# A change to a kernel

A Trainium2 kernel in raw Bass. Each change is traced through the code before it is run; then its result is given, and at the end why.

## The inputs

From the reference program:

~~~python
D_MODEL = 1024
BATCH = 1
SEQ = 512
DEPTH = 1
HEAD_DIM = 64
NSA_HEADS = D_MODEL // (2 * HEAD_DIM)
NSA_KV_GROUPS = max(1, NSA_HEADS // 4)
NSA_HPG = NSA_HEADS // NSA_KV_GROUPS
NSA_CMP_LEN = 32
NSA_CMP_STRIDE = 16
NSA_CMP_HID = 128
NSA_SEL_BLOCK = 64
NSA_SEL_TOP = 16
NSA_WINDOW = 512
NSA_Q_CHUNK = 64
MOBA_HEADS = D_MODEL // (2 * HEAD_DIM)
MOBA_BLOCK = 256
MOBA_TOP = 3
MOBA_Q_CHUNK = 32
N_EXPERTS = 32
TOP_K = 4
D_FF = 1024
SWIGLU_LIMIT = 7.0
SWIGLU_ALPHA = 1.702
MOE_BLOCK = 128
EPS = 1e-6
NEG = -1e30
FORCE_SCORE = 1e4
NSA_W = NSA_HEADS * HEAD_DIM
NSA_KV_W = NSA_KV_GROUPS * HEAD_DIM
MOBA_W = MOBA_HEADS * HEAD_DIM
MIX_W = NSA_W + MOBA_W
IN_WIDTHS = (NSA_W, NSA_KV_W, NSA_KV_W, NSA_KV_W, NSA_KV_W, NSA_KV_W, NSA_KV_W,
             3 * NSA_HEADS, MOBA_W, MOBA_W, MOBA_W)
IN_W = sum(IN_WIDTHS)
_gather_blocks = jax.vmap(jax.vmap(lambda blocks, idx: blocks[idx]))
MIX_WIDTH = D_MODEL
DA_HEADS = 4
DA_QK_DIM = 64
DA_V_DIM = 2 * DA_QK_DIM
def setup_inputs(seed=0):
    out = dict(first_inputs(seed))
    for name, value in second_inputs(seed + 1).items():
        if name != "x":
            out[name + "_2"] = value
    return out
def setup_inputs(seed=0):
    import zlib
    import numpy as np
    out = dict(_drawn_inputs(seed))
    spreads = {}
    factors = {'ada_b': 3.011,
     'ln1_g': 8.0,
     'ln2_g': 4.075,
     'nsa_q_gain': 8.0,
     'nsa_k_gain': 8.0,
     'nsa_cmp_pos': 3.671,
     'moba_q_gain': 8.0,
     'moba_k_gain': 8.0,
     'router_b': 4.09,
     'exp_b1': 8.0,
     'exp_b2': 8.0,
     'norm_w_2': 3.894,
     'q_norm_w_2': 8.0,
     'k_norm_w_2': 8.0,
     'lambda_q1_2': 8.0,
     'lambda_k1_2': 8.0,
     'lambda_q2_2': 5.86,
     'lambda_k2_2': 4.655,
     'subln_w_2': 8.0}
    for name, (base, spread) in spreads.items():
        noise = np.random.default_rng([zlib.crc32(name.encode()), seed]).standard_normal(out[name].shape)
        drawn = base * np.exp(spread * noise) if base else spread * noise
        out[name] = jnp.asarray(drawn.astype(out[name].dtype))
    for name, factor in factors.items():
        out[name] = (out[name] * factor).astype(out[name].dtype)
    return out
~~~

## The kernel

This version passes the check below. Parts that the changes do not touch are left out, as marked.

~~~python
from contextlib import ExitStack
import concourse.bass as bass
from concourse import mybir
F32 = mybir.dt.float32
I32 = mybir.dt.int32
U32 = mybir.dt.uint32
ALU = mybir.AluOpType
ACT = mybir.ActivationFunctionType
X = mybir.AxisListType.X
P = 128
S = 512
D = 1024
NT = S // P
ND = D // P
EPS = 1e-6
NEG = 1e30
HD = 64
HEADS = 8
CMP_N = 32
CMP_L, CMP_STRIDE = 32, 16
NEXP, TOPK, FF = 32, 4, 1024
CAP = 128
QUAD = 32
# ... lines 24 to 30 stand in the diff
LAMBDA_INIT = 0.2
def chunk_plan():
# ... lines 33 to 40 left out
    at, before = FIRST_SLOT, {}
    for name, part, n in plan:
        before[name, part] = at
# ... lines 44 to 46 left out
    after = [("w_in_2", i, 1) for i in range(14)] + [("w_out_2", i, 1) for i in range(4)]
    at = moe + SLOTS * NEXP
    for name, part, n in after:
        before[name, part] = at
# ... lines 51 to 57 stand in the diff
            if quads[at] == size:
# ... lines 59 to 61 left out
def two_block_layer(nc, x, vec_rows_in, misc_in, ada_w, w_in, nsa_cmp_pos, nsa_cmp_w1, nsa_cmp_w2, w_out, router_w,
                    exp_w1, exp_b1, exp_w2, exp_b2, w_in_2, w_out_2, out):
# ... lines 64 to 72 stand in the diff
        def sem(name):
            return ctx.enter_context(nc.semaphore(name))
        bank = [ctx.enter_context(nc.psum_tensor(f"bank{i}", [P, 512], F32)) for i in range(8)]
        ring = sb("ring", [P, SLOTS, 8, SW])
# ... lines 77 to 79 left out
        ident = sb("ident", [P, P])
# ... lines 81 to 83 left out
        iota_c = sb("iota_c", [P, P])
# ... lines 85 to 89 left out
        def room(at, shape, parts=P):
            n = 1
            for s in shape:
                n *= s
            assert at + n <= ARENA, (at, shape)
            ap = arena[0:parts, at:at + n]
            if len(shape) == 1:
                return ap
            if len(shape) == 2:
                return ap.rearrange("p (a b) -> p a b", b=shape[1])
            return ap.rearrange("p (a b c) -> p a b c", b=shape[1], c=shape[2])
# ... lines 101 to 103 left out
        OM = 8192
# ... lines 105 to 107 left out
        BI = OM + 4096
# ... lines 109 to 111 left out
        WK = BI + 4096
# ... lines 113 to 132 left out
        gate_w = room(OM + 2048, [8, 24])
        kv_turned = [room(OM, [S]), room(OM + 512, [S])]
# ... lines 135 to 149 stand in the diff
        gates = room(6656, [NT, NEXP])
# ... lines 151 to 162 left out
        ret_s = [work, qkT[:, 4:8, :]]
# ... lines 164 to 175 stand in the diff
        key_row, key_col = room(WK + 672, [NEXP], NEXP), sb("key_col", [NEXP, 1])
        rank_col, cnt_col, order_c = sb("rank_col", [NEXP, 1]), sb("cnt_col", [NEXP, 1]), sb("order_c", [P, 1])
# ... lines 178 to 183 left out
        src_i = sb("src_i", [P, 1], U32)
# ... lines 185 to 201 left out
        junk = small[:, junk_c:junk_c + 1]
# ... lines 203 to 225 left out
        s_done, s_bias, s_exp, t_done, t_ok, o_done, o_acc = (
            sem(n) for n in ("s_done", "s_bias", "s_exp", "t_done", "t_ok", "o_done", "o_acc"))
# ... lines 228 to 232 left out
        class BlockSignals:
# ... lines 234 to 241 stand in the diff
        w1_used, w2_used = sem("w1_used"), sem("w2_used")
# ... lines 243 to 245 left out
        waited_sp, waited_pe, waited_dve, waited_pool = (sem("waited_" + n) for n in ("sp", "pe", "dve", "pool"))
        exp_ok, over_done, over_in = sem("exp_ok"), sem("over_done"), sem("over_in")
        y_in = [sem(f"y_in{i}") for i in range(NT)]
        y_zero, turned = sem("y_zero"), sem("turned")
        y_used = sem("y_used")
        b2_t, b2_ok = sem("b2_t"), sem("b2_ok")
        hot_last_ok, y_last_ok, last_t, last_ok = (sem(n) for n in ("hot_last_ok", "y_last_ok", "last_t", "last_ok"))
# ... lines 253 to 277 left out
        def t_job(name, part, col, dst, g=None, scale=None):
            return dict(kind="T", name=name, part=part, col=col, dst=dst,
                        how="norm" if g is not None else "plain", g=g, scale=scale)
        def v_job(name, part, col, width, i0, dst, how="plain"):
# ... lines 282 to 306 left out
        at = norms = rs = 0
# ... lines 308 to 406 left out
        def act_project(act, link, jobs, after={}):
# ... lines 408 to 424 left out
        def dve_project(dve, link, jobs, after={}):
            for j in jobs:
# ... lines 427 to 429 left out
                        ins = dve.tensor_scalar(j["dst"], job_z(j), j["scale"], None, ALU.mult)
                    else:
                        ins = dve.tensor_copy(j["dst"], job_z(j))
                else:
                    dve.wait_ge(z_r, j["r_at"] + 1)
                    if j["how"] == "norm":
                        g = gain[:, j["g"]:j["g"] + 1]
                        refine_root_of(dve, link, job_r(j), mean_bank(j)[:, :], 1.0, sq[j["norm_at"] % 2])
                        ins = dve.scalar_tensor_tensor(out=j["dst"], in0=job_z(j), scalar=g, in1=job_r(j),
                                                       op0=ALU.mult, op1=ALU.mult)
                    elif j["how"] == "silu":
                        ins = dve.tensor_tensor(j["dst"], job_z(j), job_r(j), ALU.mult)
                    else:
                        ins = dve.tensor_copy(j["dst"], job_r(j))
                ins.then_inc(z_free, 1)
                if j["at"] in after:
# ... lines 446 to 462 stand in the diff
                    bias=bias8[:, h, S - P * (i + 1):S], blocks=i + 1,
                    over=None, dst=omix[:, i, 512 + HD * h:512 + HD * h + HD], add=False))
# ... lines 465 to 471 left out
        at = 0
        for steps in (nsa_steps, moba_steps, da_steps):
            for st in steps:
                st["at"] = at
                if steps is not da_steps:
                    st["p"] = (*biased, p_nsa if steps is nsa_steps else p_moba)[at % 3]
                at += 1
# ... lines 479 to 490 stand in the diff
                if st is steps[0] and banks_free:
# ... lines 492 to 498 left out
            def values(st):
# ... lines 500 to 503 left out
                for b in range(st["blocks"]):
                    mm = pe.matmul(bank[6 + n % 2][:, 0:P], probT[n % 2][:, b * P:(b + 1) * P], st["v"](b),
# ... lines 506 to 513 stand in the diff
                    values(steps[n - 3])
        def act_attend(act, steps):
            def copy(st):
# ... lines 517 to 521 left out
                act.activation(probT[n % 2][:, 0:w], bank[3 + n % 3][:, 0:w], ACT.Copy).then_inc(t_ok, 1)
# ... lines 523 to 539 left out
        def modulate_part(dve, m):
# ... lines 541 to 546 left out
            else:
                dve.wait_ge(ada_done, m)
                ins = dve.scalar_tensor_tensor(out=ada_sum[ch], in0=w, scalar=s, in1=ada_sum[ch],
# ... lines 550 to 554 left out
        def dve_attend(dve, link, steps, beside=False):
# ... lines 556 to 561 left out
                    link(dve.tensor_tensor(c, st["over"], c, ALU.mult))
# ... lines 563 to 566 left out
                    ins = dve.scalar_tensor_tensor(out=st["dst"], in0=bank[6 + n % 2][:, st["v0"]:st["v0"] + st["vw"]], scalar=c,
                                                   in1=st["dst"], op0=ALU.mult, op1=ALU.add)
                else:
                    ins = dve.tensor_scalar(st["dst"], bank[6 + n % 2][:, st["v0"]:st["v0"] + st["vw"]], c, None, ALU.mult)
# ... lines 571 to 586 left out
            def scores(st):
                for m in range(2):
                    n = O_MOBA + 2 * (st["at"] - O_MOBA) + m
                    if n >= O_MOBA + 4:
                        pe.wait_ge(s_bias, n - 3)
                    pe.matmul(bank[n % 4][:, :], st["q"][m], st["k"][m], start=True, stop=True).then_inc(s_done, 1)
# ... lines 593 to 647 left out
                dve.tensor_copy(st["dst"], bank[6 + st["at"] % 2][:, 0:P]).then_inc(o_acc, 1)
# ... lines 649 to 735 left out
        def _(sp):
            def rows(ap):
                return ap.rearrange("(k p) n -> p k n", p=P)
            def load(name, part, n, m):
# ... lines 740 to 766 left out
                else:
                    src, c0 = {"kv_cmp": (w_in, 512), "kv_slc": (w_in, 768), "kv_win": (w_in, 1024),
                               "q_moba": (w_in, 1304), "k_moba": (w_in, 1816), "v_moba": (w_in, 2328),
                               "w_out": (w_out, 0), "w_in_2": (w_in_2, 0), "w_out_2": (w_out_2, 0)}[name]
                    c0 += SW * part
                    sp.dma_start(dst, rows(src[0])[:, :, c0:c0 + SW]).then_inc(landed[slot(n)], 16)
# ... lines 773 to 779 stand in the diff
                             w1_rows[:, k, bass.ds(e, 1), :].rearrange("p e n -> p (e n)")).then_inc(signal, 16)
            def second_rows(e, q, signal):
                sp.dma_start(ring[:, 8 + q, :, :].rearrange("p a b -> p (a b)"),
                             w2_rows[:, q, bass.ds(e, 1), :, :].rearrange("p e j n -> p (e j n)")).then_inc(signal, 16)
# ... lines 784 to 827 left out
        def _(pool):
            count = [0]
            def link(ins):
                count[0] += 1
                ins.then_inc(pool_c, 1)
                pool.wait_ge(pool_c, count[0])
            pool.memset(ones[:, :], 1.0).then_inc(consts, 1)
            link(pool.memset(ident[:, :], 0.0))
            pool.affine_select(out=ident[:, :], in_=ident[:, :], compare_op=ALU.not_equal, fill=1.0, base=0,
                               pattern=[[-1, P]], channel_multiplier=1).then_inc(consts, 1)
            link(pool.memset(head_mean[:, :], 0.0))
            for a in range(2):
                pool.memset(head_mean[HD * a:HD * a + HD, HD * a:HD * a + HD], 1.0 / HD).then_inc(consts, 1)
            pool.wait_ge(consts, 4)
            pool.affine_select(out=before_tok[:, :], in_=ones[:, :], compare_op=ALU.is_gt, fill=0.0, base=0,
                               pattern=[[1, P]], channel_multiplier=-1).then_inc(consts, 1)
            pool.iota(iota_c[:, :], pattern=[[1, P]], base=0, channel_multiplier=0,
# ... lines 845 to 851 stand in the diff
            pool.memset(eps, EPS).then_inc(consts, 1)
            pool.iota(work[:, 0, :], pattern=[[-1, S]], base=S - P, channel_multiplier=1,
                      allow_small_or_imprecise_dtypes=True).then_inc(dist_ok, 1)
            for h in range(HEADS):
                pool.wait_ge(scaled_ok, h + 1)
                pool.affine_select(out=bias8[:, h, :], in_=bias8[:, h, :], compare_op=ALU.is_ge, fill=NEG,
                                   base=S - P, pattern=[[-1, S]], channel_multiplier=1).then_inc(bias_ok, 1)
# ... lines 859 to 880 left out
            for n in range(NEXP):
                link(pool.memset(rank_at[:, n:n + 1], float(RANK_AT[n])))
# ... lines 883 to 897 stand in the diff
                pool.sem_inc(waited_pool, 1)
# ... lines 899 to 913 stand in the diff
            pool.wait_ge(h2_out, 16 * NT)
            fetch(main, 1, QUADS[0])
            pool.wait_ge(main.xt, 2)
            fetch(main, 2, QUADS[1])
            for n in range(NEXP + 1):
                if n + 2 < NEXP:
# ... lines 920 to 932 stand in the diff
# ... lines 933 to 937 left out
        def _(act):
            count = [0]
            def link(ins):
                count[0] += 1
                ins.then_inc(ac, 1)
                act.wait_ge(ac, count[0])
# ... lines 944 to 999 left out
            act.activation(posmT, bank[3][0:NEXP, :], ACT.Copy).then_inc(turned_ok, 1)
            def rows_in(sg, n, to, quads):
                rows = QUAD * quads
# ... lines 1003 to 1007 left out
# ... lines 1008 to 1028 stand in the diff
                    gates_of(main, n + 1, QUADS[n])
                if n >= 1:
                    if n < NEXP:
                        if n >= 2:
                            act.wait_ge(main.free, n - 1)
# ... lines 1034 to 1042 stand in the diff
            with act.If(extra > 0):
# ... lines 1044 to 1050 stand in the diff
                act.dma_start(y_rows[i], y_dram[P * i:P * (i + 1), :]).then_inc(y_in[i], 16)
# ... lines 1052 to 1085 left out
        def _(pe):
# ... lines 1087 to 1208 left out
            def indices(sg, n, route_at, quads):
                rows = QUAD * quads
                pe.wait_ge(sg.hot, n)
                for i in range(NT):
                    mm = pe.matmul(bank[4][0:rows, 0:4], onehot[:, i, 0:rows], route_at[:, i, :], start=(i == 0),
# ... lines 1214 to 1225 stand in the diff
                for a in halves:
                    for k in range(4):
# ... lines 1228 to 1239 stand in the diff
                    w = ring[:, k, :, :].rearrange("p a b -> p (a b)").rearrange("p (h n) -> p h n", h=2)
# ... lines 1241 to 1246 left out
                        mm.then_inc(w1_used, 1)
# ... lines 1248 to 1265 stand in the diff
            FILLS = [fill_of(MOE0 + s) for s in range(SLOTS)]
# ... lines 1267 to 1289 left out
            for n in range(NEXP + 1):
                def wait_slot(s):
                    pe.wait_ge(landed[s], 16 * ((n if s < 8 else n - 1) + FILLS[s]))
# ... lines 1293 to 1302 stand in the diff
                        if n + 1 < NEXP:
                            if n == 0:
                                pe.wait_ge(main.dst, 1)
                                pe.wait_ge(main.meta, 2)
# ... lines 1307 to 1315 stand in the diff
                    if n >= 1:
# ... lines 1317 to 1327 stand in the diff
                    pe.matmul(bank[7][:, :], b2_keep[:, P * t:P * (t + 1)], gatesT, start=True, stop=True)\
                      .then_inc(b2_t, 1)
                if n >= 1:
                    if n + 1 < NEXP:
# ... lines 1332 to 1349 stand in the diff
            extra = pe.value_load(extra_i[0:1, 0:1], min_val=0, max_val=31)
            with pe.If(extra > 0):
                with pe.Fori(0, extra) as o:
                    indices(over, o + 1, route_o, 4)
                    spread(over, o + 1, 4)
                    turn_rows(over, o * 16 + 16, 4)
# ... lines 1356 to 1366 stand in the diff
                for t in range(ND):
# ... lines 1368 to 1402 left out
        def _(dve):
            count = [0]
            def link(ins):
                count[0] += 1
                ins.then_inc(dv, 1)
                dve.wait_ge(dv, count[0])
            def bc(ap, shape):
                return ap.to_broadcast(shape)
# ... lines 1411 to 1530 left out
            dve_attend(dve, link, moba_steps)
# ... lines 1532 to 1542 stand in the diff
            dve.wait_ge(lam_in, 16)
# ... lines 1544 to 1579 left out
            def settle(sg, ins):
                if sg is main:
                    link(ins)
                else:
                    dve.drain()
            def who(sg, base, at, rows):
                dve.tensor_tensor(onehot[:, :, 0:rows], bc(base.unsqueeze(1), [P, NT, rows]), bc(at, [P, NT, rows]),
                                  ALU.is_equal).then_inc(sg.hot, 1)
            def who_at(n):
                rows = QUAD * QUADS[n]
# ... lines 1590 to 1607 stand in the diff
                                         bc(b1_one.unsqueeze(2), [P, 16, QUAD])))
            def swiglu(sg, n, quads):
                for g in range(quads):
                    ins = dve.tensor_tensor(u_in[:, g, :], bank[g][:, :], b1_rows, ALU.add)
                ins.then_inc(sg.u_in, 1)
                dve.wait_ge(sg.u_in, n)
                dve.tensor_scalar(g_t[:, 0:quads, :], u_in[:, 0:quads, 0:SW], LIMIT, None, ALU.min).then_inc(sg.g, 1)
                settle(sg, dve.tensor_scalar(l_t[:, 0:quads, :], u_in[:, 0:quads, SW:2 * SW], LIMIT, -LIMIT, ALU.min, ALU.max))
                dve.wait_ge(sg.g, n)
# ... lines 1617 to 1626 stand in the diff
                                     in1=tie_row[:, :], op0=ALU.mult, op1=ALU.add)
# ... lines 1628 to 1658 left out
            for n in range(NEXP):
# ... lines 1660 to 1672 left out
                if n in B2_AT:
                    t = n - B2_AT[0]
                    dve.wait_ge(b2_t, t + 1)
                    dve.scalar_tensor_tensor(out=resT[:, t, :], in0=bank[7][:, :], scalar=mod[:, 40 + t:41 + t],
# ... lines 1677 to 1692 stand in the diff
            dve.wait_ge(main.free, NEXP - 1)
            extra = dve.value_load(extra_i[0:1, 0:1], min_val=0, max_val=31)
            with dve.If(extra > 0):
                with dve.Fori(0, extra) as o:
                    dve.wait_ge(over.free, o + 1)
# ... lines 1698 to 1731 left out
                    ins.then_inc(over.hot, 1)
                    sources(over, o + 1, CAP)
                    targets(over, o + 1, meta_r[0], dst_r[0], 4)
# ... lines 1735 to 1740 stand in the diff
                                         in1=resT[:, t, :], op0=ALU.mult, op1=ALU.add).then_inc(res_ok, 1)
            dve.wait_ge(lam_in, 16)
            for m in range(2):
                dve.tensor_tensor_reduce(out=lam_rows[:, 2 * m, :], in0=lam_rows[:, 2 * m, :], in1=lam_rows[:, 2 * m + 1, :],
                                         scale=1.0, scalar=0.0, op0=ALU.mult, op1=ALU.add, accum_out=lam[:, m:m + 1])
# ... lines 1746 to 1820 left out
    rows = [_np.asarray(inputs[n]).reshape(-1, P) for n in ("ada_b", "ln1_g", "ln2_g", "norm_w_2", "c")]
    for n in ("nsa_q_gain", "nsa_k_gain", "moba_q_gain", "moba_k_gain", "q_norm_w_2", "k_norm_w_2"):
        gain = _np.asarray(inputs[n])
        rows.append(_np.concatenate([gain, gain], axis=1))
# ... lines 1825 to 1842 left out
~~~

## The check

Each version is built for the chip and then run in the instruction-level simulator with its race detector on. The run must end, and the outputs must be finite and agree with the reference within bounds. A version can fail by a data race, a semaphore race, a deadlock, NaN or inf, wrong values, a read of memory that it has not written, or a refusal by the build. The simulator fills memory that was never written with NaN and refuses most reads of bytes that still belong to an earlier tile. The race detector takes semaphore waits and drains, with what follows from them, as order. Queue order serves between TensorE's matmuls and transposes, except in the row-tile case below; on another engine it does not order a compute instruction's write after an earlier compute instruction's read, whatever the distance. It also counts as data races, when nothing orders them, two engines on one PSUM bank and 32-partition quadrant, reads included; two matmuls from different row tiles of one tiling mode into one bank and quadrant; and two Pool instructions in which different Q7 cores both read or both write the same 16 partitions, the cores being counted from each operand's start partition. A wait on an engine's compute instruction covers its earlier compute instructions. Most reads of SBUF or PSUM bytes last written under another tensor's name are refused, padding included.

## Change 1, to the kernel above

~~~diff
--- before.py
+++ after.py
@@ -24,7 +24,7 @@
 SLOTS = 12
 SW = 256
 FIRST_SLOT = 7
-JUNK = S
+EMPTY = 16 * S
 EARLY = 8
 ADA_PE = (1, 4)
 ALPHA, LIMIT = 1.702, 7.0
@@ -51,7 +51,7 @@
         at += n
     return plan, after, before, moe
 def expert_places():
-    quads = [4] + [4, 2, 3] * 3 + [3, 2, 3] * 7 + [2]
+    quads = [3, 3, 2, 3, 2, 3, 3, 2, 3, 4, 3, 2, 3, 2, 3, 3, 2, 3, 3, 2, 3, 2, 3, 4, 3, 2, 3, 3, 2, 3, 3, 2]
     ranks, n = [0] * NEXP, 1
     for size in (4, 3, 2):
         for at in range(1, NEXP):
@@ -64,9 +64,11 @@
     PLAN, AFTER, PLACE, MOE0 = chunk_plan()
     QUADS, RANK_AT = expert_places()
     ROWS_BY = [QUAD * sum(QUADS[:n]) for n in range(NEXP + 1)]
-    PARTS_BY = [sum(QUADS[:n]) for n in range(NEXP + 1)]
+    PARTS, PUTS = {2: 1, 3: 2, 4: 2}, {2: 1, 3: 2, 4: 1}
+    PARTS_BY = [sum(PARTS[q] for q in QUADS[:n]) for n in range(NEXP + 1)]
+    PUTS_BY = [sum(PUTS[q] for q in QUADS[:n]) for n in range(NEXP + 1)]
     h2_dram = nc.dram_tensor("h2_rows", (S, D), F32, kind="Internal").ap()
-    y_dram = nc.dram_tensor("expert_sums", (JUNK + CAP, D), F32, kind="Internal").ap()
+    y_dram = nc.dram_tensor("expert_sums", (S, D), F32, kind="Internal").ap()
     with ExitStack() as ctx:
         def sb(name, shape, dt=F32):
             return ctx.enter_context(nc.sbuf_tensor(name, shape, dt))
@@ -135,15 +137,15 @@
         nsa_gate = sb("nsa_gate", [P, NT, 24])
         xg = room(0, [D])
         xgT = [room(1024 + D * n, [ND, CAP]) for n in range(2)]
-        actT = room(3072, [2, 4, P])
+        actT = room(3072, [4, 8, QUAD])
         zeros = room(3072, [D])
         onehot = room(4096, [NT, CAP])
         route = room(4608, [NT, NEXP, 4])
         b1T, b1_rows, b1_one = room(5120, [16, NEXP]), room(5632, [512]), room(7808, [16])
         u_in = room(OM + 1024, [4, 512])
-        y_last, hot_last = u_in[:, 0, :].rearrange("p (g n) -> p g n", g=2), u_in[:, 2:4, :]
+        y_last, hot_last = u_in[:, 0, :], u_in[:, 2, :]
         posmT = room(OM + 1024, [S], NEXP)
-        ybuf = room(OM + 3072, [4, SW])
+        ybuf = room(OM + 3072, [D])
         g_t, l_t, s_t, act_t = (room(BI + D * n, [4, SW]) for n in range(4))
         sel = room(6400, [NT, NEXP])
         posm = room(6528, [NT, NEXP])
@@ -164,12 +166,13 @@
         ret_dist = omix[:, 2:4, 512:960]
         ret_tmp = omix[:, 0:2, 512:960]
         m8 = sb("m8", [P, NT, 8])
-        meta = sb("meta", [P, 4])
+        meta, part_of = room(WK + 256, [8]), room(WK + 272, [2, 4])
         meta_r = [room(WK + 1024 + 16 * n, [4, 4]) for n in range(4)]
         dst_r = [sb(f"dst_r{n}", [P, 4], U32) for n in range(4)]
         dst_f = sb("dst_f", [P, 4])
-        repl = room(WK, [4, P])
-        slot_row, slot_base = sb("slot_row", [P, 4]), sb("slot_base", [P, 4])
+        repl = room(WK, [P])
+        slot_row, slot_base = room(WK + 288, [3]), room(WK + 296, [3])
+        empty_row, half_of = sb("empty_row", [P, 1]), sb("half_of", [P, 1])
         quad = sb("quad", [P, 1])
         tie_row, tie_col = sb("tie_row", [NEXP, NEXP]), sb("tie_col", [NEXP, 1])
         rank_at, rows_at = sb("rank_at", [NEXP, NEXP]), sb("rows_at", [P, NEXP])
@@ -234,8 +237,8 @@
             def __init__(self, n):
                 self.hot, self.idx, self.meta, self.src, self.got, self.xt, self.xt_ok = (
                     sem(n + w) for w in ("hot", "idx", "meta", "src", "got", "xt", "xt_ok"))
-                self.u, self.u_in, self.g, self.sig, self.act, self.at, self.at_ok = (
-                    sem(n + w) for w in ("u", "u_in", "g", "sig", "act", "at", "at_ok"))
+                self.u, self.u_in, self.g, self.sig, self.act, self.at_ok = (
+                    sem(n + w) for w in ("u", "u_in", "g", "sig", "act", "at_ok"))
                 self.rows, self.dst, self.y, self.y_ok, self.put, self.free = (
                     sem(n + w) for w in ("rows", "dst", "y", "y_ok", "put", "free"))
         main, over = BlockSignals("m_"), BlockSignals("o_")
@@ -446,17 +449,15 @@
                     after[j["at"]]()
         nsa_steps, moba_steps, da_steps = [], [], []
         for br in range(2):
-            for h in [0, 4, 1, 5, 2, 6, 3, 7]:
-                half = HD * (h // 4)
-                for i in range(NT):
+            for i, h in [(i, h) for t in range(4) for i in range(NT) for h in (t, t + 4)]:
+                    half = HD * (h // 4)
                     nsa_steps.append(dict(
                         q=qkT[half:half + HD, h % 4, i * P:(i + 1) * P], k=qkT[half:half + HD, 4 + br, 0:P * (i + 1)],
                         v=lambda kt, br=br: vtok[:, kt, P * br:P * br + P], vw=HD, v0=half,
                         bias=bias8[:, h, S - P * (i + 1):S], blocks=i + 1,
                         over=nsa_gate[:, i, 3 * h + br + 1:3 * h + br + 2], dst=omix[:, i, HD * h:HD * h + HD], add=True))
-        for h in range(HEADS):
-            half = HD * (h % 2)
-            for i in range(NT):
+        for i, h in [(i, h) for t in range(4) for i in range(NT) for h in (2 * t, 2 * t + 1)]:
+                half = HD * (h % 2)
                 moba_steps.append(dict(
                     q=qkT[half:half + HD, h // 2, i * P:(i + 1) * P], k=qkT[half:half + HD, 4 + h // 2, 0:P * (i + 1)],
                     v=lambda kt, h=h: vtok[:, kt, P * (h // 2):P * (h // 2) + P], vw=HD, v0=half,
@@ -479,12 +480,13 @@
         O_NSA, O_MOBA, O_DA = len(nsa_steps), len(nsa_steps) + len(moba_steps), at
         S_DA = O_MOBA + 2 * len(da_steps)
         def pe_attend(pe, steps, banks_free=None):
-            def scores(st):
-                n = st["at"]
+            def scores(a, b):
+                n = b["at"]
                 if n >= 3:
                     pe.wait_ge(s_bias, n - 2)
-                pe.matmul(bank[n % 3][:, 0:P * st["blocks"]], st["q"], st["k"], start=True, stop=True)\
-                  .then_inc(s_done, 1)
+                for st in (a, b):
+                    pe.matmul(bank[st["at"] % 3][:, 0:P * st["blocks"]], st["q"], st["k"], start=True, stop=True)\
+                      .then_inc(s_done, 1)
             def turn(st):
                 n = st["at"]
                 pe.wait_ge(s_exp, n + 1)
@@ -506,8 +508,8 @@
                                    start=(b == 0), stop=(b == st["blocks"] - 1))
                 mm.then_inc(o_done, 1)
             for n in range(len(steps) + 3):
-                if n < len(steps):
-                    scores(steps[n])
+                if n < len(steps) and n % 2 == 0:
+                    scores(steps[n], steps[n + 1])
                 if 2 <= n <= len(steps) + 1:
                     turn(steps[n - 2])
                 if n >= 3:
@@ -773,7 +775,7 @@
             for name, part, m in PLAN:
                 load(name, part, PLACE[name, part], m)
             w1_rows = exp_w1[0].rearrange("e (k p) n -> p k e n", p=P)
-            w2_rows = exp_w2[0].rearrange("e (q p j) n -> p q e j n", p=P, j=2)
+            w2_rows = exp_w2[0].rearrange("e (p q j) n -> p q e j n", p=P, j=2)
             b1_cols = exp_b1[0].rearrange("e (h c n) -> c e h n", h=2, c=4)
             def first_rows(e, k, signal):
                 sp.dma_start(ring[:, k, :, :].rearrange("p a b -> p (a b)"),
@@ -845,7 +847,7 @@
                       allow_small_or_imprecise_dtypes=True).then_inc(consts, 1)
             pool.iota(tok_id, pattern=[[P, NT]], base=0, channel_multiplier=1,
                       allow_small_or_imprecise_dtypes=True).then_inc(consts, 1)
-            pool.iota(junk, pattern=[[1, 1]], base=JUNK, channel_multiplier=1,
+            pool.iota(junk, pattern=[[1, 1]], base=EMPTY, channel_multiplier=1,
                       allow_small_or_imprecise_dtypes=True).then_inc(consts, 1)
             pool.affine_select(out=row_ok, in_=ones[:, 0:NT], compare_op=ALU.is_ge, fill=0.0, base=-(CMP_L - 1),
                                pattern=[[P, NT]], channel_multiplier=1).then_inc(consts, 1)
@@ -883,15 +885,16 @@
                 link(pool.memset(rows_at[:, n:n + 1], float(QUAD * QUADS[n])))
             for c in range(4):
                 link(pool.memset(quad[QUAD * c:QUAD * (c + 1), :], float(c)))
-            pool.iota(slot_row[:, :], pattern=[[4 * QUAD, 4]], base=4 * JUNK, channel_multiplier=4,
+            link(pool.memset(half_of[0:HD, :], 0.0))
+            link(pool.memset(half_of[HD:P, :], 1.0))
+            pool.iota(empty_row[:, :], pattern=[[1, 1]], base=EMPTY, channel_multiplier=1,
                       allow_small_or_imprecise_dtypes=True).then_inc(places_in, 1)
             pool.wait_ge(o_acc, O_MOBA)
             pool.wait_ge(s_bias, O_MOBA)
             link(pool.memset(zeros[:, :], 0.0))
-            for i in range(NT + 1):
+            for i in range(NT):
                 pool.dma_start(y_dram[i * P:(i + 1) * P, :], zeros[:, :]).then_inc(y_zero, 16)
-            pool.wait_ge(y_zero, 16 * (NT + 1))
-            y_quarters = y_dram.rearrange("r (c n) -> (r c) n", c=4)
+            pool.wait_ge(y_zero, 16 * NT)
             def fetch(sg, n, quads):
                 rows = QUAD * quads
                 pool.wait_ge(sg.src, n)
@@ -899,15 +902,21 @@
                 pool.indirect_dma_start(xg[0:rows, :], None, h2_dram, bass.IndirectOffsetOnAxis(src_i[0:rows, 0:1], 0),
                                         bounds_check=S - 1, oob_is_err=False)\
                     .then_inc(sg.got, 16)
-            def put(sg, n, before, dst, quads):
+            y_halves, y_quarters = (y_dram.rearrange("r (c n) -> (r c) n", c=c) for c in (2, 4))
+            def put_rows(sg, to, limit, index, rows):
+                pool.sem_inc(waited_pool, 1)
+                pool.indirect_dma_start(to, bass.IndirectOffsetOnAxis(index, 0), rows, None, bounds_check=limit,
+                                        compute_op=ALU.add, oob_is_err=False).then_inc(sg.put, 16)
+            def put(sg, n, parts, puts, dst, quads):
                 pool.wait_ge(sg.dst, n)
-                for g in range(quads):
-                    pool.wait_ge(sg.y_ok, before + (g + 1))
-                    pool.sem_inc(waited_pool, 1)
-                    pool.indirect_dma_start(y_quarters, bass.IndirectOffsetOnAxis(dst[:, g:g + 1], 0), ybuf[:, g, :],
-                                            None, bounds_check=4 * (JUNK + CAP) - 1, compute_op=ALU.add)\
-                        .then_inc(sg.put, 16)
-                pool.wait_ge(sg.put, 16 * before + 16 * quads)
+                pool.wait_ge(sg.y_ok, parts + PARTS[quads])
+                if quads == 4:
+                    put_rows(sg, y_dram, S - 1, dst[:, 0:1], ybuf)
+                else:
+                    put_rows(sg, y_halves, 2 * S - 1, dst[:, 0:1], ybuf[:, 0:2 * SW])
+                if quads == 3:
+                    put_rows(sg, y_quarters, 4 * S - 1, dst[:, 1:2], ybuf[:, 2 * SW:3 * SW])
+                pool.wait_ge(sg.put, 16 * puts + 16 * PUTS[quads])
                 pool.sem_inc(sg.free, 1)
             pool.sem_inc(over.free, 1)
             link(pool.memset(xg, 0.0))
@@ -920,13 +929,13 @@
                     pool.wait_ge(main.xt, 2 * (n + 2))
                     fetch(main, n + 3, QUADS[n + 2])
                 if 1 <= n < NEXP:
-                    put(main, n, PARTS_BY[n - 1], dst_r[(n - 1) % 4], QUADS[n - 1])
+                    put(main, n, PARTS_BY[n - 1], PUTS_BY[n - 1], dst_r[(n - 1) % 4], QUADS[n - 1])
             pool.wait_ge(r_dv, 1)
             extra = pool.value_load(extra_i[0:1, 0:1], min_val=0, max_val=31)
             with pool.If(extra > 0):
                 with pool.Fori(0, extra) as o:
                     fetch(over, o + 1, 4)
-                    put(over, o + 1, o * 4, dst_r[0], 4)
+                    put(over, o + 1, o * PARTS[4], o * PUTS[4], dst_r[0], 4)
             pool.wait_ge(res_ok, 2 * ND)
             pool.iota(bias4[:, 0, :], pattern=[[-1, 896]], base=384, channel_multiplier=1,
                       allow_small_or_imprecise_dtypes=True).then_inc(dist_ok, 1)
@@ -1008,21 +1017,15 @@
             def gates_of(sg, n, quads):
                 act.wait_ge(sg.g, n)
                 act.activation(s_t[:, 0:quads, :], g_t[:, 0:quads, :], ACT.Sigmoid, scale=ALPHA).then_inc(sg.sig, 1)
-            def hidden_in(sg, n, quads):
-                for j in range(2):
-                    act.wait_ge(sg.at, n + (j + 1))
-                    act.activation(actT[:, j, 0:quads, :], bank[6 + j][:, 0:P * quads].rearrange("p (g t) -> p g t", t=P),
-                                   ACT.Copy).then_inc(sg.at_ok, 1)
+            PIECES = {2: [(0, 512, 0)], 3: [(0, 512, 0), (512, SW, 1)], 4: [(0, 512, 0), (512, 512, 0)]}
             def rows_done(sg, n, gate, quads):
                 act.wait_ge(sg.dst, n)
                 act.wait_ge(sg.y, n)
-                for g in range(quads):
-                    act.activation(ybuf[:, g, :], bank[4 + g // 2][:, SW * (g % 2):SW * (g % 2 + 1)], ACT.Copy,
+                for at, width, g in PIECES[quads]:
+                    act.activation(ybuf[:, at:at + width], bank[4 + at // 512][:, at % 512:at % 512 + width], ACT.Copy,
                                    scale=gate[:, g, 2:3]).then_inc(sg.y_ok, 1)
             rows_in(main, 0, xgT[0], QUADS[0])
             for n in range(NEXP + 1):
-                if n >= 1:
-                    hidden_in(main, 2 * (n - 1), QUADS[n - 1])
                 if n + 1 < NEXP:
                     rows_in(main, 2 * (n + 1), xgT[(n + 1) % 2], QUADS[n + 1])
                 if n < NEXP:
@@ -1034,9 +1037,7 @@
                         rows_done(main, n, meta_r[(n - 1) % 4], QUADS[n - 1])
             act.wait_ge(main.dst, NEXP)
             act.wait_ge(main.y, NEXP)
-            for g in range(QUADS[-1]):
-                act.activation(y_last[:, g, :], bank[4 + g // 2][:, SW * (g % 2):SW * (g % 2 + 1)], ACT.Copy,
-                               scale=meta_r[(NEXP - 1) % 4][:, g, 2:3]).then_inc(y_last_ok, 1)
+            act.activation(y_last, bank[4][:, :], ACT.Copy, scale=meta_r[(NEXP - 1) % 4][:, 0, 2:3]).then_inc(y_last_ok, 1)
             act.wait_ge(main.free, NEXP - 1)
             act.wait_ge(r_dv, 1)
             extra = act.value_load(extra_i[0:1, 0:1], min_val=0, max_val=31)
@@ -1044,7 +1045,6 @@
                 with act.Fori(0, extra) as o:
                     rows_in(over, o * 2, xgT[0], 4)
                     gates_of(over, o + 1, 4)
-                    hidden_in(over, o * 2, 4)
                     rows_done(over, o + 1, meta_r[0], 4)
                     act.wait_ge(over.free, o + 2)
             for i in range(NT):
@@ -1214,12 +1214,10 @@
                                    stop=(i == NT - 1))
                 mm.then_inc(sg.idx, 1)
             def spread(sg, n, quads):
-                rows = QUAD * quads
+                rows, cols = QUAD * quads, 8 if quads == 3 else 4
                 pe.wait_ge(sg.meta, n)
-                for g in range(quads):
-                    mm = pe.matmul(bank[4][:, 16 + 4 * g:20 + 4 * g], repl[0:rows, g, :], meta[0:rows, :], start=True,
-                                   stop=True)
-                mm.then_inc(sg.rows, 1)
+                pe.matmul(bank[4][:, 16:16 + cols], ident[:, :] if quads == 4 else repl[0:rows, :],
+                          meta[0:rows, 0:cols], start=True, stop=True).then_inc(sg.rows, 1)
             def turn_rows(sg, n, quads, halves=range(2)):
                 rows = QUAD * quads
                 pe.wait_ge(sg.got, n)
@@ -1228,12 +1226,6 @@
                         mm = pe.transpose(bank[6 + a][:, rows * k:rows * (k + 1)],
                                           xg[0:rows, P * (4 * a + k):P * (4 * a + k + 1)], ident[0:rows, 0:rows])
                     mm.then_inc(sg.xt, 1)
-            def turn_hidden(sg, n, quads, halves=range(2)):
-                pe.wait_ge(sg.act, n)
-                for j in halves:
-                    for g in range(quads):
-                        mm = pe.transpose(bank[6 + j][:, P * g:P * (g + 1)], act_t[:, g, :].rearrange("p (n j) -> p j n", j=2)[:, j, :], ident[:, :])
-                    mm.then_inc(sg.at, 1)
             def first_layer(sg, rowsT, quads, wait_slot, used, between=lambda k: None):
                 for k in range(ND):
                     wait_slot(k)
@@ -1248,18 +1240,17 @@
                     between(k)
                 if not used:
                     mm.then_inc(sg.u, 1)
+            SECOND = {4: [(4 + h, c, c, 2 * SW * h, 2 * SW) for h in range(2) for c in range(4)],
+                      2: [(4, c, c % 2, 2 * SW * (c // 2), 2 * SW) for c in range(4)]}
+            SECOND[3] = SECOND[2] + [(5, c, 2, SW * c, SW) for c in range(4)]
             def second_layer(sg, quads, wait_slot, used):
                 for q in range(4):
                     wait_slot(8 + q)
                     for j in range(2):
-                        w = ring[:, 8 + q, 4 * j:4 * j + 4, :]
-                        for g in range(quads):
-                            for c in range(4):
-                                mm = pe.matmul(bank[4 + g // 2][QUAD * c:QUAD * (c + 1), SW * (g % 2):SW * (g % 2 + 1)],
-                                               actT[:, j, g, QUAD * q:QUAD * (q + 1)], w[:, c, :],
-                                               start=(q == 0 and j == 0 and g % 2 == 0),
-                                               stop=(q == 3 and j == 1 and (g % 2 == 1 or g == quads - 1)),
-                                               skip_group_check=True)
+                        w = ring[:, 8 + q, 4 * j:4 * j + 4, :].rearrange("p a b -> p (a b)")
+                        for b, c, g, col, width in SECOND[quads]:
+                            mm = pe.matmul(bank[b][QUAD * c:QUAD * (c + 1), 0:width], actT[:, g, 2 * q + j, :],
+                                           w[:, col:col + width], start=(q == 0 and j == 0), stop=(q == 3 and j == 1))
                     if used and q < 3:
                         mm.then_inc(w2_used, 1)
                 mm.then_inc(sg.y, 1)
@@ -1293,10 +1284,6 @@
                 def between(k):
                     if k == 2 and n - 1 in B2_AT:
                         pe.wait_ge(b2_ok, n - B2_AT[0])
-                    if n >= 2 and k in (1, 2):
-                        turn_hidden(main, n, QUADS[n - 1], [k - 1])
-                    if n == 1 and k in (5, 6):
-                        turn_hidden(main, n, QUADS[n - 1], [k - 5])
                     if k == 3:
                         if n >= 2:
                             pe.wait_ge(main.y_ok, PARTS_BY[n - 1])
@@ -1307,9 +1294,7 @@
                             spread(main, n + 2, QUADS[n + 1])
                     if k == 4 and n + 2 < NEXP:
                         indices(main, n + 3, route[:, :, n + 2, :], QUADS[n + 2])
-                    if k in (5, 6) and n + 1 < NEXP and n != 1:
-                        if n >= 2:
-                            pe.wait_ge(main.at_ok, 2 * n)
+                    if k in (5, 6) and n + 1 < NEXP:
                         turn_rows(main, 16 * (n + 2), QUADS[n + 1], [k - 5])
                 if n < NEXP:
                     pe.wait_ge(main.xt_ok, 2 * (n + 1))
@@ -1317,11 +1302,7 @@
                         pe.wait_ge(main.u_in, n)
                     first_layer(main, xgT[n % 2], QUADS[n], wait_slot, True, between)
                 else:
-                    turn_hidden(main, n, QUADS[n - 1])
                     pe.wait_ge(main.y_ok, PARTS_BY[n - 1])
-                if n == 1:
-                    pe.wait_ge(main.at_ok, 2 * n)
-                    turn_rows(main, 16 * (n + 2), QUADS[n + 1])
                 if n in B2_AT:
                     t = n - B2_AT[0]
                     pe.wait_ge(main.xt_ok, 2 * (n + 2))
@@ -1332,18 +1313,16 @@
                         pe.wait_ge(main.dst, n + 2)
                     if n + 2 < NEXP:
                         pe.wait_ge(main.meta, n + 3)
-                    pe.wait_ge(main.at_ok, 2 * n)
+                    pe.wait_ge(main.at_ok, n)
                     second_layer(main, QUADS[n - 1], wait_slot, True)
             pe.wait_ge(main.u_in, NEXP)
-            pe.wait_ge(main.at_ok, 2 * NEXP)
             pe.wait_ge(hot_last_ok, 1)
-            pe.wait_ge(y_last_ok, QUADS[-1])
-            for j in range(2):
-                for g in range(QUADS[-1]):
-                    for c in range(4):
-                        rows = slice(QUAD * c, QUAD * (c + 1))
-                        mm = pe.matmul(bank[2 * c + j][:, :], y_last[rows, g, P * j:P * (j + 1)], hot_last[rows, g, :],
-                                       start=(g == 0), stop=(g == QUADS[-1] - 1))
+            pe.wait_ge(y_last_ok, 1)
+            for t in range(4):
+                for h in range(2):
+                    rows = slice(HD * h, HD * (h + 1))
+                    mm = pe.matmul(bank[4 * h + t][:, :], y_last[rows, P * t:P * (t + 1)], hot_last[rows, :], start=True,
+                                   stop=True)
                 mm.then_inc(last_t, 1)
             pe.wait_ge(last_ok, ND)
             pe.wait_ge(r_dv, 1)
@@ -1356,11 +1335,10 @@
                     pe.wait_ge(over.xt_ok, o * 2 + 2)
                     pe.wait_ge(over_in, o * (16 * SLOTS) + 16 * SLOTS)
                     first_layer(over, xgT[0], 4, lambda s: None, False)
-                    turn_hidden(over, o + 1, 4)
-                    pe.wait_ge(over.at_ok, o * 2 + 2)
+                    pe.wait_ge(over.at_ok, o + 1)
                     pe.wait_ge(over.dst, o + 1)
                     second_layer(over, 4, lambda s: None, False)
-                    pe.wait_ge(over.y_ok, o * 4 + 4)
+                    pe.wait_ge(over.y_ok, o * PARTS[4] + PARTS[4])
             pe.matmul(bank[2][:, 510:512], ident[:, :], ident[:, 0:2], start=True, stop=True).then_inc(over_done, 1)
             for i in range(NT):
                 pe.wait_ge(y_in[i], 16)
@@ -1532,11 +1510,23 @@
             dve_out(dve, 0, mod[:, 16:24], 0)
             dve_norm(dve, link, 1, a2, hs_ok)
             dve.wait_ge(places_in, 1)
-            link(dve.scalar_tensor_tensor(out=slot_row[:, :], in0=bc(quad[:, :], [P, 4]), scalar=-4.0 * QUAD,
-                                          in1=slot_row[:, :], op0=ALU.mult, op1=ALU.add))
-            dve.tensor_tensor(slot_base[:, :], slot_row[:, :], bc(quad[:, :], [P, 4]), ALU.add)
-            link(dve.tensor_copy(repl[:, :, :].rearrange("p g (c t) -> p g c t", c=4),
-                                 bc(ident[:, :].rearrange("p (g t) -> p g t", g=4).unsqueeze(2), [P, 4, 4, QUAD])))
+            dve.tensor_scalar(slot_row[:, 0:1], half_of[:, :], -float(HD), empty_row[:, :], ALU.mult, ALU.add)
+            dve.tensor_scalar(slot_row[:, 1:2], quad[:, :], -float(QUAD), empty_row[:, :], ALU.mult, ALU.add)
+            link(dve.tensor_copy(slot_row[:, 2:3], empty_row[:, :]))
+            dve.tensor_scalar(slot_row[:, 0:1], slot_row[:, 0:1], 2.0, None, ALU.mult)
+            link(dve.tensor_scalar(slot_row[:, 1:2], slot_row[:, 1:2], float(HD), 4.0, ALU.add, ALU.mult))
+            dve.tensor_tensor(slot_base[:, 0:1], slot_row[:, 0:1], half_of[:, :], ALU.add)
+            dve.tensor_tensor(slot_base[:, 1:2], slot_row[:, 1:2], quad[:, :], ALU.add)
+            dve.tensor_copy(slot_base[:, 2:3], slot_row[:, 2:3])
+            dve.memset(part_of[0:HD, 0, :], 1.0)
+            dve.memset(part_of[0:HD, 1, :], 0.0)
+            dve.memset(part_of[HD:P, 0, :], 0.0)
+            link(dve.memset(part_of[HD:P, 1, :], 1.0))
+            dve.memset(part_of[HD:P, 1, 1:2], 2.0)
+            dve.tensor_copy(repl[0:HD, :].rearrange("p (h t) -> p h t", h=2),
+                            bc(ident[0:HD, 0:HD].unsqueeze(1), [HD, 2, HD]))
+            link(dve.tensor_copy(repl[HD:HD + QUAD, :].rearrange("p (h t) -> p h t", h=4),
+                                 bc(ident[HD:HD + QUAD, HD:HD + QUAD].unsqueeze(1), [QUAD, 4, QUAD])))
             dve.sem_inc(repl_ok, 1)
             dve.wait_ge(r_pe, 1)
             dve.tensor_copy(lgT, bank[6][0:NEXP, :]).then_inc(lgT_ok, 1)
@@ -1590,18 +1580,25 @@
                 who(main, iota_c[:, 0:rows], posp[:, :, n:n + 1], rows)
             def sources(sg, n, rows):
                 dve.wait_ge(sg.idx, n)
-                dve.tensor_copy(meta[0:rows, :], bank[4][0:rows, 0:4]).then_inc(sg.meta, 1)
-                dve.wait_ge(sg.meta, n)
                 if sg is main and n >= 2:
                     dve.wait_ge(main.got, 16 * (n - 1))
-                dve.tensor_scalar(src_i[0:rows, :], meta[0:rows, 0:1], float(S), None, ALU.add).then_inc(sg.src, 1)
+                dve.tensor_scalar(src_i[0:rows, :], bank[4][0:rows, 0:1], float(S), None, ALU.add).then_inc(sg.src, 1)
+                if rows == 3 * QUAD:
+                    ins = dve.tensor_tensor(meta[0:rows, :].rearrange("p (g c) -> p g c", g=2),
+                                            bc(bank[4][0:rows, 0:4].unsqueeze(1), [rows, 2, 4]), part_of[0:rows, :, :],
+                                            ALU.mult)
+                else:
+                    ins = dve.tensor_copy(meta[0:rows, 0:4], bank[4][0:rows, 0:4])
+                ins.then_inc(sg.meta, 1)
             def targets(sg, n, to, dst, quads):
                 dve.wait_ge(sg.rows, n)
-                settle(sg, dve.tensor_copy(to[:, 0:quads, :], bank[4][:, 16:16 + 4 * quads].rearrange("p (g c) -> p g c", c=4)))
-                settle(sg, dve.tensor_tensor(dst_f[:, 0:quads], to[:, 0:quads, 3], slot_row[:, 0:quads], ALU.mult))
-                settle(sg, dve.scalar_tensor_tensor(out=dst_f[:, 0:quads], in0=to[:, 0:quads, 1], scalar=4.0,
-                                                    in1=dst_f[:, 0:quads], op0=ALU.mult, op1=ALU.subtract))
-                dve.tensor_tensor(dst[:, 0:quads], dst_f[:, 0:quads], slot_base[:, 0:quads], ALU.add).then_inc(sg.dst, 1)
+                at = slice(2, 3) if quads == 4 else slice(0, 2 if quads == 3 else 1)
+                m = at.stop - at.start
+                settle(sg, dve.tensor_copy(to[:, 0:m, :], bank[4][:, 16:16 + 4 * m].rearrange("p (g c) -> p g c", c=4)))
+                settle(sg, dve.tensor_tensor(dst_f[:, 0:m], to[:, 0:m, 3], slot_row[:, at], ALU.mult))
+                settle(sg, dve.scalar_tensor_tensor(out=dst_f[:, 0:m], in0=to[:, 0:m, 1], scalar=1.0 if quads == 4 else 2.0,
+                                                    in1=dst_f[:, 0:m], op0=ALU.mult, op1=ALU.subtract))
+                dve.tensor_tensor(dst[:, 0:m], dst_f[:, 0:m], slot_base[:, at], ALU.add).then_inc(sg.dst, 1)
             def biases(sg, e):
                 settle(sg, dve.tensor_copy(b1_one.unsqueeze(2), b1T[:, :, bass.ds(e, 1)]))
                 settle(sg, dve.transpose(b1_rows.rearrange("p (k q) -> p k q", q=QUAD),
@@ -1617,10 +1614,16 @@
                 settle(sg, dve.scalar_tensor_tensor(out=l_t[:, 0:quads, :], in0=l_t[:, 0:quads, :], scalar=1.0,
                                                     in1=g_t[:, 0:quads, :], op0=ALU.add, op1=ALU.mult))
                 dve.wait_ge(sg.sig, n)
+                def by_row(t):
+                    return t[:, 0:quads, :].rearrange("p g (f b) -> p g f b", b=8)
+                dve.tensor_tensor(act_t[:, 0:quads, :].rearrange("p g (b f) -> p g f b", b=8), by_row(l_t), by_row(s_t),
+                                  ALU.mult).then_inc(sg.act, 1)
+            def turn_hidden(sg, n, quads):
+                dve.wait_ge(sg.act, n)
                 if sg is main and n >= 2:
-                    dve.wait_ge(main.at, 2 * (n - 1))
-                dve.tensor_tensor(act_t[:, 0:quads, :], l_t[:, 0:quads, :], s_t[:, 0:quads, :], ALU.mult)\
-                   .then_inc(sg.act, 1)
+                    dve.wait_ge(main.y, n - 1)
+                dve.transpose(actT[:, 0:quads, :, :].rearrange("p g b t -> p (g b t)"),
+                              act_t[:, 0:quads, :].rearrange("p g n -> p (g n)")).then_inc(sg.at_ok, 1)
             who(main, iota_c[:, 0:QUAD * QUADS[0]], posm[:, :, 0:1], QUAD * QUADS[0])
             dve.tensor_copy(cnt_col[:, :], bank[6][0:NEXP, 0:1])
             dve.scalar_tensor_tensor(out=key_row[:, :], in0=bank[7][0:NEXP, NEXP * NT:NEXP * (NT + 1)], scalar=float(NEXP),
@@ -1677,16 +1680,16 @@
                                              in1=resT[:, t, :], op0=ALU.mult, op1=ALU.add).then_inc(b2_ok, 1)
                 dve.wait_ge(w1_used, 8 * (n + 1))
                 swiglu(main, n + 1, QUADS[n])
+                turn_hidden(main, n + 1, QUADS[n])
             to_last = meta_r[(NEXP - 1) % 4]
-            for g in range(QUADS[-1]):
-                for i in range(NT):
-                    ins = dve.tensor_scalar(hot_last[:, g, P * i:P * (i + 1)], iota_c[:, :], float(P * i), to_last[:, g, 1:2],
-                                            ALU.add, ALU.is_equal)
+            for i in range(NT):
+                ins = dve.tensor_scalar(hot_last[:, P * i:P * (i + 1)], iota_c[:, :], float(P * i), to_last[:, 0, 1:2],
+                                        ALU.add, ALU.is_equal)
             ins.then_inc(hot_last_ok, 1)
             dve.wait_ge(b2_ok, ND)
-            for j in range(2):
+            for j in range(4):
                 dve.wait_ge(last_t, j + 1)
-                for t in range(j, ND, 2):
+                for t in (j, 4 + j):
                     dve.scalar_tensor_tensor(out=resT[:, t, :], in0=bank[t][:, :], scalar=mod[:, 40 + t:41 + t],
                                              in1=resT[:, t, :], op0=ALU.mult, op1=ALU.add).then_inc(last_ok, 1)
             dve.wait_ge(last_ok, ND)
@@ -1735,6 +1738,7 @@
                     dve.wait_ge(over_in, o * (16 * SLOTS) + 16 * SLOTS)
                     dve.wait_ge(over.u, o + 1)
                     swiglu(over, o + 1, 4)
+                    turn_hidden(over, o + 1, 4)
             dve.wait_ge(y_used, NT)
             for t in range(ND):
                 dve.scalar_tensor_tensor(out=resT[:, t, :], in0=bank[t][:, :], scalar=mod[:, 40 + t:41 + t],
~~~

### Trace

**1. Hunks.**
- Constants: `JUNK` becomes `EMPTY = 8192`, `QUADS` is reordered, and `PARTS`, `PUTS` and `PUTS_BY` are new.
- Memory: `y_dram` shrinks to S rows. `actT`, `ybuf`, `y_last` and `hot_last` get new shapes. `meta`, `part_of`, `repl`, `slot_row` and `slot_base` move into the arena at WK.
- Attention: steps are ordered in head pairs, and `scores(a, b)` issues two matmuls.
- SP: `w2_rows` becomes `(p q j)`.
- Pool: `half_of` and `empty_row` are added; put uses one or two scatters with bounds.
- ACT: `hidden_in` goes and `rows_done` works in pieces.
- PE: `spread` is one matmul, `turn_hidden` goes, `second_layer` is retiled, and so is the last expert.
- DVE: new slot setup, `sources`, `targets`, a permuted `act_t`, and `dve.transpose` into `actT` with `at_ok`.

**2. Attention pairs.** NSA heads t and t+4 start at partitions 0 and 64, as do MoBA 2t and 2t+1. Each list has an even length.
- For n=0: banks 0 and 1, no wait. For b=3: `s_bias >= 1` frees bank 2 (step 2, first use) and bank 0 (step 0). For b=65: `>= 63` covers steps 61 and 62, the earlier users of banks 1 and 2.
- Does the pair race across row tiles? The two banks differ, and reuse of a bank by the other tile is behind `s_bias`.
- Can `s_done` be met by the wrong matmul? TensorE matmuls finish in program order by the Trainium skill's TensorE page, and `da_steps` already issues two increments in a row.
- Can it deadlock? At trip n, PE needs the bias of step n-2, while turns through n-3 and values through n-4 have been issued. The DVE body is left out; the printed waits show no cycle.

**3. Places.** The list has 32 entries: two 4s, nineteen 3s, eleven 2s. Place 0 shrinks from 4 to 3 while `who` takes `posm[:, :, 0:1]` directly. Could more than 96 tokens be lost? `rows_at` is filled from `QUADS` and the overflow path remains; its arithmetic is left out.

**4. Target indices.**
- Two quads: `slot_row` is 2*(8192 + p%64), and base adds p//64. A hit gives 2*tok + p//64; a miss is at least 16384, above 1023, and is dropped with `oob_is_err=False`.
- Three quads: column 0 is the same. In column 1, `part_of[64:,1,1]` is 2, so 2.0*2*tok gives 4*tok, and quad is added. A miss is 4*(8256 + p%32) plus quad, above 2047.
- Four quads: tok, or 8192+p.

`repl` rows 0..63 repeat twice and rows 64..95 four times, so the one matmul gives p%64 in columns 0-3 and 64+p%32 in 4-7. Every row and column read of `meta` is written: 8 columns at 96 rows, 4 otherwise.

**5. Second layer layout.** `act_t[32c+t, g, 32b+f]` holds hidden 256c+8f+b. After the 32x32 transpose, `actT[32c+f, g, b, t]` holds hidden 8p+b. `w2_rows` row is 8p+2q+j and the matmul takes `2*q + j`: equal.
- `SECOND[2]`: partition 32c+t carries token 32(c%2)+t and half c//2, matching dst.
- `SECOND[3]` bank 5: token 64+t, quarter c, matching column 1.
- `SECOND[4]`: token p, bank 4+h.

Each bank and quadrant holds a single group, so no `first_mm` clears another's bits under the Trainium skill's PSUM rules. `skip_group_check` is gone; interleaved groups now sit in distinct quadrants. The simulator's view of that is not printed.

**6. Operand legality.** The by-row output has three free dims ([256,q],[1,32],[32,8]), and `tensor_tensor` carries three 3-D patterns. The 96-row `meta` product has one PSUM input. Partition starts in the new DVE lines are 0 and 64. The DVE transpose is blockwise 32x32, which is wanted here.

**7. Semaphores of the expert loop.**
- n=0: `xt_ok 2`, spread 2, indices 3, rows of expert 1 turned at k=5,6.
- n=1: rows of expert 2 now turn at k=5,6. `got` 48 needs fetch 3, which needs `xt 4` from trip 0 and `src 3`; idx 3 came at k=4 of trip 0. Banks 6/7 are free by `xt_ok 4`.
- DVE `turn_hidden(n+1)` waits `main.y` n, and PE's `second_layer` first waits `dst` n+2 and `meta` n+3. Does DVE make those before it blocks? Rows n+2 and idx n+3 come at k=3,4 of the same PE trip, and the DVE trip's omitted lines precede `swiglu`. The n=0 waits (`dst 1`, `meta 2`) fit that pipeline, but the omitted lines do not print it.
- n=31: DVE waits y 31, given in PE trip 31; `at_ok 31` came before.

`y_ok` increments are 1, 2, 2 for 2, 3, 4 quads, equal to `PARTS`. Scatters are 1, 2, 1, equal to `PUTS`. Over uses o*2+2 and o+1 consistently.

**8. Removed waits.** `main.at` guarded `act_t` against PE; now only DVE reads it, and the next `link` covers that read. `actT` reuse is guarded by `main.y`. `zeros` shares `actT`'s bytes; Pool waits `y_zero >= 64` before any fetch, hence before the first transpose. `src_i` keeps its `got` wait before the write. Both bank 4 reads in `sources` precede or carry `meta`, which PE waits for.

**9. Arena moves.** All new small rooms end by WK+299, inside old `repl`'s 512 columns, so lifetime past the setup is unchanged. One difference: the first write, `slot_row` at WK+288, no longer follows a `link`. Does `dve_norm` end with an unwaited access there? Its body is left out; the rest of setup is separated by links, including `part_of` before its 2.0 overwrite.

**10. Two scatters in flight.** For three quads, both add to `y_dram` without a wait between. They address different tokens of one expert, so bytes are disjoint; the wait on `put` closes the next expert.

**11. Last expert.** `QUADS[-1]` is 2. `y_last` partition 64h+t carries half h; `bank[4h+t]` becomes `resT` block 4h+t, read by DVE at `last_t` t+1, which covers the h=0 matmul. Row tiles 0 and 64 go to different banks. Bank 4 is free by `y_last_ok`, bank 5 by `y_ok`, banks 0-3 by `u_in 32`. ACT's write over `u_in` follows `main.y 32`, hence `at_ok 32` and all of DVE's reads.

**12. Weighing.** No printed line gives a fault. The riskiest new access is the DVE transpose into `actT` while PE may still read it; `dve.wait_ge(main.y, n - 1)` closes it. What remains are the unprinted position of `sources` in the DVE loop and the end of `dve_norm`. The forecast is a pass.

Verdict before the run: it passes the check (chance of passing: 74 in 100).

### Result

The version passed the check. It also gave the right result on a Trainium2 chip.

## Why change 1 passed

A near version failed with a data race:

~~~text
PsumBankConflict: PSUM bank conflict (core 0): PE WRITE(bank4) and the earlier DVE READ(bank4) both use PSUM bank 4, partitions 0-31, and nothing orders them: the earlier instruction is DVE instruction #912 and engine PE is only synchronized with DVE instructions through #911.
Prior Instruction I-15900 : DVE TensorScalarPtr wait:S[m_got]>=16 out=[dt.uint32@src_i_set:[[1, 96], [1, 1]]] in=[dt.float32@bank4_set:[[512, 96], [1, 1]], 512] op0=AluOpType.add reverse0=False op1=AluOpType.bypass reverse1=False apply_transpose=False is_tensor_scalar_addr=False is_scalar_tensor_tensor=False is_tensor_tensor_scan=False negate_second_output=False  update:S[m_src]++1
[cut]
~~~

From that version to this one:

~~~diff
--- before.py
+++ after.py
@@ -1581,4 +1581,7 @@
             def sources(sg, n, rows):
                 dve.wait_ge(sg.idx, n)
+                if sg is main and n >= 2:
+                    dve.wait_ge(main.got, 16 * (n - 1))
+                dve.tensor_scalar(src_i[0:rows, :], bank[4][0:rows, 0:1], float(S), None, ALU.add).then_inc(sg.src, 1)
                 if rows == 3 * QUAD:
                     ins = dve.tensor_tensor(meta[0:rows, :].rearrange("p (g c) -> p g c", g=2),
@@ -1588,8 +1591,4 @@
                     ins = dve.tensor_copy(meta[0:rows, 0:4], bank[4][0:rows, 0:4])
                 ins.then_inc(sg.meta, 1)
-                dve.wait_ge(sg.meta, n)
-                if sg is main and n >= 2:
-                    dve.wait_ge(main.got, 16 * (n - 1))
-                dve.tensor_scalar(src_i[0:rows, :], bank[4][0:rows, 0:1], float(S), None, ALU.add).then_inc(sg.src, 1)
             def targets(sg, n, to, dst, quads):
                 dve.wait_ge(sg.rows, n)
~~~

The place that could most easily have broken is bank 4 in `sources`. PE's next write there comes from `spread`, behind `pe.wait_ge(sg.meta, n)`, or, from trip 1 on, from `second_layer`, behind `pe.wait_ge(main.meta, n + 3)`. DVE must therefore have finished every read of bank 4 in `sources` by the instruction that raises `meta`; the later read in `targets` is behind `dst` or, for n = 2, behind the next `meta`.

This version issues the `src_i` read first, `dve.tensor_scalar(src_i[0:rows, :], bank[4][0:rows, 0:1], ...)`, and puts `ins.then_inc(sg.meta, 1)` on the later bank 4 read. By the checker's rule, a wait on an engine's compute instruction covers its earlier compute instructions, so `meta` covers both reads.

In the near version the `src_i` read came after `meta`. The message names it: DVE #912, waiting `S[m_got]>=16` (so n = 2, 96 rows), with PE synchronized only through #911. #911 is likely the `meta` producer and the PE write likely `spread`; the message prints neither. DVE's own `dve.wait_ge(sg.meta, n)` held nothing back on PE.

Before change 1 `src_i` was computed from `meta[0:rows, 0:1]` in SBUF, so in `sources` only the `meta` copy read the bank.

The Trainium skill's PSUM page calls a TensorE write beside a VectorE access of one bank and quadrant a hardware error, at disjoint columns too. No chip run of the near version is shown.

The trace in hindsight. Step 8 decided it: "Both bank 4 reads in `sources` precede or carry `meta`, which PE waits for." That is the order the near version lacked, although step 12 ranked the `actT` transpose as the riskiest access.

Step 1 has false details. It says that `QUADS` "is reordered", but its make-up changes too: the old list has four 4s, seventeen 3s and eleven 2s, the new one two, nineteen and eleven. `part_of` is new, so it does not "move". And `repl` is listed among names that "move into the arena at WK". It already stood there as `room(WK, [4, P])` and only shrank, as step 9's "old `repl`'s 512 columns" implies.

Steps 2, 3, 7 and 9 leaned on left-out lines: the attention DVE body, the overflow arithmetic, the position of `sources` in the expert loop, and `dve_norm`. The pass settles the doubts of 7 and 9 for the checker, and the simulator's view of the interleaved groups in step 5.

To carry over. When a change makes a second instruction read a PSUM bank directly, check that the semaphore on which TensorE waits before its next write to that bank is raised by the last such read, by a later compute instruction of that engine, or behind a wait or an explicit drain that covers that read, not by an earlier compute instruction alone.
